# A change to a kernel

A Trainium2 kernel in Tile. Each change is traced through the code before it is run; then its result is given, and at the end why.

## The inputs

From the reference program:

~~~python
D_MODEL = 1024
BATCH = 1
SEQ = 256
DEPTH = 1
MEM_LEN = 256
DA_HEADS = 4
DA_HEAD_DIM = 64
DA_V_DIM = 2 * DA_HEAD_DIM
DA_QK_WIDTH = DA_HEADS * 2 * DA_HEAD_DIM
DA_WIDTH = DA_HEADS * DA_V_DIM
RW_HEADS = 4
RW_HEAD_DIM = 64
RW_WIDTH = RW_HEADS * RW_HEAD_DIM
RW_DECAY_LORA = 64
RW_AAA_LORA = 64
RW_GATE_LORA = 128
RW_COLS = 3 * RW_WIDTH + RW_DECAY_LORA + RW_AAA_LORA + RW_GATE_LORA
MEM_HEADS = 4
MEM_HEAD_DIM = 64
MEM_WIDTH = MEM_HEADS * MEM_HEAD_DIM
D_MIX = DA_WIDTH + RW_WIDTH + MEM_WIDTH
D_IN = 2 * DA_QK_WIDTH + DA_WIDTH + RW_COLS + MEM_WIDTH
Q_BLOCK = 128
N_GROUPS = 4
EXPERTS_PER_GROUP = 4
N_EXPERTS = N_GROUPS * EXPERTS_PER_GROUP
TOP_K_IN_GROUP = 2
D_EXPERT = 512
RMS_EPS = 1e-6
RW_GN_EPS = 64e-5
MASK_VALUE = -1e30
DEPTH_2 = 2
HEAD_DIM = 64
N_HEADS = D_MODEL // HEAD_DIM
A_HEADS = N_HEADS // 2
A_BRANCHES = ((128, 1), (512, 4), (2048, 16))
B_HEADS = N_HEADS - A_HEADS
B_Q_RANK = D_MODEL // 4
IDX_HEADS = 8
IDX_DIM = 32
TOPK_MAX = 256
def setup_inputs(seed=0):
    out = dict(first_inputs(seed))
    for name, value in second_inputs(seed + 1).items():
        if name != "x":
            out[name + "_2"] = value
    return out
def setup_inputs(seed=0):
    import zlib
    import numpy as np
    out = dict(_drawn_inputs(seed))
    spreads = {}
    factors = {'da_lambda_q2': 2.722,
     'da_lambda_k2': 22.514,
     'rw_w2': 22.561,
     'rw_k_k': 23.313,
     'rw_k_a': 3.92,
     'rw_gn_w': 18.435,
     'rw_gn_b': 29.231,
     'mem_norm': 7.357,
     'mem_q_norm': 7.652,
     'mem_k_norm': 8.0,
     'b_group_router': 15.965,
     'b_expert_router': 30.75,
     'final_g_2': 23.823,
     'hyb_cq_g_2': 49.007,
     'swa_sinks_2': 11.321,
     'da_q_norm': 8.0,
     'da_k_norm': 5.717,
     'da_lambda_q1': 46.376,
     'da_lambda_k1': 64.0,
     'da_subln': 6.274,
     'ffn_norm': 6.031,
     'norm_g_2': 2.695,
     'rel_bias_table_2': 3.867}
    for name, (base, spread) in spreads.items():
        noise = np.random.default_rng([zlib.crc32(name.encode()), seed]).standard_normal(out[name].shape)
        drawn = base * np.exp(spread * noise) if base else spread * noise
        out[name] = jnp.asarray(drawn.astype(out[name].dtype))
    for name, factor in factors.items():
        out[name] = (out[name] * factor).astype(out[name].dtype)
    return out
~~~

## The kernel

This version passes the check below. Parts that the changes do not touch are left out, as marked.

~~~python
import itertools
import math
from contextlib import ExitStack, contextmanager
import numpy as np
import concourse.bacc as _bacc
import concourse.bass as bass
import concourse.tile as _tile
from concourse import mybir
from concourse.bass_utils import run_bass_kernel_spmd as _run
F32 = mybir.dt.float32
F32R = mybir.dt.float32r
BF16 = mybir.dt.bfloat16
I32 = mybir.dt.int32
AF = mybir.ActivationFunctionType
OP = mybir.AluOpType
AX = mybir.AxisListType
PSUM = bass.MemoryType.PSUM
DRAM = bass.MemoryType.DRAM
# ... lines 19 to 24 stand in the diff
        nc = self.nc
        self.const = ctx.enter_context(tc.tile_pool(name="const", bufs=1))
        self.wk = ctx.enter_context(tc.tile_pool(name="wk", bufs=2))
        self.dram = ctx.enter_context(tc.tile_pool(name="dram", bufs=1, space=DRAM))
        self.raw0 = ctx.enter_context(tc.tile_pool(name="raw0", bufs=RAW))
        self.base = [self.raw0] * RAW
        self.wsp = ctx.enter_context(tc.tile_pool(name="wsp", bufs=NW))
        self.lend = ctx.enter_context(tc.tile_pool(name="lend", bufs=NV))
        self.ahead, self.nsc = [], 3
        self.n = 0
        self.setup()
    def nm(self, s):
        self.n += 1
        return f"{s}_{self.n}"
    @contextmanager
    def banks(self, **count):
        self.nbank = count
        with self.tc.tile_pool(name=self.nm("pp"), bufs=1, space=PSUM) as self.pp:
            yield
    def bank(self, tag):
        return self.pp.tile([128, 512], F32, name=self.nm(tag), tag=tag, bufs=self.nbank[tag])
    def acc(self):
        return self.bank("acc")
    def trp(self):
        return self.bank("tr")
    def rkb(self):
        return self.bank("rk")
    def setup(self):
        nc = self.nc
        self.ident = self.const.tile([128, 128], F32, name="ident")
# ... lines 55 to 65 left out
    def col(self, name, i=0, n=1):
        o = COLS[name][0]
        return self.cols[:, o + i:o + i + n]
    def load(self, src, pieces=1):
        if self.ahead:
            return self.ahead.pop(0)
        r = next(self.ring).tile([128, 4096], F32, name=self.nm("raw"), tag="raw")
        n = src.shape[-1] // pieces
        for i in range(0, src.shape[-1], n):
            self.nc.sync.dma_start(r[:, i:i + n], src[:, i:i + n])
        return r
    def split(self, x):
        nc = self.nc
        n = x.shape[-1]
        p = next(self.splits)
        hi, lo = (p.tile([128, 1024], F32, name=self.nm(z), tag=z).bitcast(F32R) for z in ("wh", "wl"))
        nc.scalar.copy(hi[:, :n], x)
        nc.vector.tensor_tensor(lo[:, :n], x, hi[:, :n].bitcast(F32), OP.subtract)
        return hi, lo
# ... lines 85 to 89 left out
    def rstd(self, ss, eps, out=None):
        r = self.wk.tile([128, ss.shape[-1]], F32, name=self.nm("rstd"), tag="rstd", bufs=8) if out is None else out
        self.nc.gpsimd.tensor_scalar(r, ss, eps, None, OP.add)
        self.nc.gpsimd.tensor_tensor(r, r, self.mhalf.to_broadcast(list(r.shape)), OP.pow)
# ... lines 94 to 99 left out
    def prep(self, h, gain, into=None):
# ... lines 101 to 103 left out
        def fill(t):
            for a in range(2):
# ... lines 106 to 113 left out
                g = self.col(gain, a * 4, 4)
                nc.vector.tensor_tensor(xf, p3, g.unsqueeze(2).to_broadcast([128, 4, 128]), OP.mult)
                nc.scalar.copy(dh, xf)
# ... lines 117 to 119 left out
    def proj2(self, w, ncol, xh, xl, first):
# ... lines 121 to 123 left out
        parts = [self.split(w[:, i * 1024:(i + 1) * 1024]) for i in range(8 * ncol // 1024)]
        def one(t, k):
            hi, lo = parts[k // kk]
# ... lines 127 to 139 left out
    def weights(self, extra, nsplit):
        with ExitStack() as st:
            pools = list(self.base)
            if extra:
                pools += [st.enter_context(self.tc.tile_pool(name=self.nm("raw"), bufs=extra))] * extra
# ... lines 145 to 155 left out
    def ffn(self, h, idx, x, follow):
# ... lines 157 to 160 left out
        wsrc = self.I[f"ffn{idx}"]
        for j in range(6):
            n = 512 if j < 5 else 256
            if j < 5:
                wg = self.load(wsrc[2 * j])
                g = self.proj2(wg, 512, xh, xl, j == 0)
                wu = self.load(wsrc[2 * j + 1])
                u = self.proj2(wu, 512, xh, xl, j == 0)
            else:
                wgu = self.load(wsrc[10])
                g = self.proj2(wgu[:, :2048], 256, xh, xl, False)
                u = self.proj2(wgu[:, 2048:], 256, xh, xl, False)
            for t in range(2):
# ... lines 174 to 182 left out
                nc.scalar.copy(dh, p3)
                nc.vector.tensor_sub(hl[:, 4 * j:4 * j + n // 128, t * 128:(t + 1) * 128], p3, dh.bitcast(F32))
        src = [wsrc[11 + b][:, :(4 if b < 5 else 2) * 1024] for b in range(6)]
        x, after = follow()
        list(self.project_back(src, hh, hl, h, range(22), TAIL[idx], after, scale=0.5))
        return x
    def bias_vectors(self):
        nc = self.nc
        oh = self.sb([1024], "bias_const")[:32, :2 * BL + 32]
        nc.scalar.dma_start(oh, self.I["bconst"])
        ps = self.trp()
        nc.tensor.matmul(ps[:32, :BL], oh[:, 2 * BL:], oh[:, :BL], start=True, stop=True)
        rows = oh[:, BL:2 * BL]
        nc.vector.tensor_add(rows, ps[:32, :BL], rows)
        self.bvec = self.dram.tile([32, BL], F32, name="bvec")
        nc.scalar.dma_start(self.bvec, rows)
    def load_bias(self, h0):
        b = self.ph.tile([128, 4, T], F32, name=self.nm("bias"), tag="bias", bufs=2)
        v = self.bvec
        src = bass.AP(v.tensor, v.offset + h0 * BL, [[1, 128], [BL, 4], [1, T]])
        self.nc.scalar.dma_start(b, src)
        return b
    def row_bc(self, cols):
# ... lines 206 to 210 left out
        nc.scalar.copy(bc, ps[:, :T])
        return bc
    def by_k(self, w, n, nk=8):
        kk = 1024 // n
        ps = [self.split(w[:, k * n:min(k + kk, nk) * n]) for k in range(0, nk, kk)]
# ... lines 216 to 220 left out
    def by_col(self, w, c, nk=8):
        hi, lo = self.split(w[:, c * nk * 128:(c + 1) * nk * 128])
# ... lines 223 to 237 left out
    def attn_scores(self, qT, kT, biases, sink=None, raw=False):
        nc, wk = self.nc, self.ph
        out, dens = [], []
        for e in range(2):
            r = slice(64 * e, 64 * e + 64)
            ps = self.acc()
            nc.tensor.matmul(ps[:, 0:128], qT[r, 0:128], kT[r, 0:128], start=True, stop=True)
            nc.tensor.matmul(ps[:, 128:384], qT[r, 128:256], kT[r, :], start=True, stop=True)
            s = wk.tile([128, 384], F32, name=self.nm("sc"), tag="sc", bufs=self.nsc)
            nm = wk.tile([128, 2], F32, name=self.nm("nm"), tag="nm", bufs=4)
# ... lines 248 to 258 left out
            if not raw:
                for b, sl in ((0, slice(0, 128)), (1, slice(128, 384))):
                    nc.vector.tensor_scalar(s[:, sl], s[:, sl], den[:, b:b + 1], None, OP.mult)
            out.append(s)
            dens.append(den)
        return (out, dens) if raw else out
    def attn_out(self, s2, v, vcol, oh, ol, j):
        nc, wk = self.nc, self.ph
        po = self.acc()
        for e in range(2):
            r = slice(64 * e, 64 * e + 64)
            pt = self.trp()
            for i in range(3):
                nc.tensor.transpose(pt[:, i * 128:(i + 1) * 128], s2[e][:, i * 128:(i + 1) * 128], self.ident)
            pT = wk.tile([128, 384], F32, name=self.nm("pT"), tag="pT", bufs=2)
            nc.scalar.copy(pT, pt[:, :384])
            c = vcol[e]
            nc.tensor.matmul(po[r, :T], v[0][:, c:c + 64], pT[:, :T], start=True, stop=False)
            nc.tensor.matmul(po[r, 128:T], v[1][:, c:c + 64], pT[:, T:], start=False, stop=True)
        nc.scalar.copy(oh[:, j, :], po[:, :T])
        nc.vector.tensor_sub(ol[:, j, :], po[:, :T], oh[:, j, :].bitcast(F32))
    def staggered(self, n, first, second, then=()):
        kept = first(0)
        then = iter(then)
        for j in range(n):
            ahead = first(j + 1) if j + 1 < n else next(then, None)
            second(j, kept)
            kept = ahead
        for _ in then:
            pass
    def project_back(self, wsrc, xh, xl, h, order, tail, after, scale=None, tags=("acc",) * 4):
        nc = self.nc
        y = [[self.bank(tags[2 * t + a]) for a in range(2)] for t in range(2)]
        order = list(order)
        parts = {}
        for b, src in enumerate(wsrc):
            wd = self.load(src)
            for i in sorted(range(src.shape[-1] // 1024), key=lambda i: order.index(4 * b + i)):
                parts[4 * b + i] = self.split(wd[:, i * 1024:(i + 1) * 1024])
        def one(t, k, a):
            ts = slice(t * 128, (t + 1) * 128)
            s = slice(a * 512, (a + 1) * 512)
            self.mm3(y[t][a], (xh[:, k, ts], xl[:, k, ts]), (parts[k][0][:, s], parts[k][1][:, s]), k == order[0],
                     k == order[-1])
        for k in order[:-tail]:
            for t in range(2):
                for a in range(2):
                    one(t, k, a)
        yield
        for t in range(2):
            for k in order[-tail:-1]:
                for a in range(2):
                    one(t, k, a)
            for a in range(2):
                one(t, order[-1], a)
                s = slice(a * 512, (a + 1) * 512)
                if scale is None:
                    nc.vector.tensor_add(h[t][:, s], y[t][a], h[t][:, s])
                else:
                    nc.vector.scalar_tensor_tensor(h[t][:, s], y[t][a], scale, h[t][:, s], OP.mult, OP.add)
            after(t)
    def o_tiles(self):
        return [self.ph.tile([128, 8, T], F32R, name=self.nm("o" + c), tag="o" + c, bufs=1) for c in "hl"]
    def evac_rows(self, ps, bc, scale, tag, bufs):
        x = self.ph.tile([128, T], F32, name=self.nm(tag), tag=tag, bufs=bufs)
        self.nc.vector.scalar_tensor_tensor(x, ps[:, :T], scale, bc, OP.mult, OP.mult)
        return x
    def head_bias(self, b, i):
        return b[:, i, 127::-1], b[:, i, ::-1]
    def swa(self, h, x, follow):
        W = self.I["swa"]
        xh, xl, rs = x
        kv = self.projN(self.by_k(self.load(self.I["swa_kv"]), 256), 0, 256, xh, xl, True)
        v = self.natural([ps[:, 128:] for ps in kv], self.pair(128, "vs0", "vs1"), rs)
        kT = [self.repeated_T([ps[:, 64 * g:64 * g + 64] for ps in kv], rs, "kT", 2) for g in range(2)]
        bc = self.row_bc(rs)
        oh, ol = self.o_tiles()
        raws, bias = {}, {}
        def first(j):
# ... lines 338 to 340 left out
            if c == 0:
                raws[g] = self.load(W[g])
            qT = self.evac_rows(self.projT(self.by_col(raws[g], c), xh, xl), bc, 0.125, "qT", 2)
            return self.attn_scores(qT, kT[g], [self.head_bias(bias[0], 2 * (j % 2) + e) for e in range(2)],
                                    self.col("sinks", 2 * j, 2))
        x, after = follow()
        self.staggered(8, first, lambda j, s2: self.attn_out(s2, v, [64 * (j // 4)] * 2, oh, ol, j),
                       self.project_back([W[2], W[3]], oh, ol, h, range(8), TAIL["swa"], after))
        return x
    def natural(self, ps, out, rs):
        for t in range(2):
            self.nc.scalar.activation(out[t], ps[t][:, :out[t].shape[-1]], AF.Copy, scale=rs[t])
        return out
    def repeated_T(self, ps, rs, tag, bufs):
        out = self.ph.tile([128, T], F32, name=self.nm(tag), tag=tag, bufs=bufs)
        pt = self.trp()
        n = ps[0].shape[-1]
# ... lines 358 to 366 left out
    def hyb(self, h, x, follow):
        nc, wk = self.nc, self.ph
        W = self.I["hyb"]
# ... lines 370 to 374 left out
        ps = self.projN(self.by_k(self.load(self.I["hyb_c"]), 296), 0, 296, xh, xl, True)
# ... lines 376 to 380 left out
        for t in range(2):
# ... lines 382 to 389 left out
            nc.vector.tensor_tensor(xf[:, :2], p3, self.col("cq_g", 0, 2).unsqueeze(2).to_broadcast([128, 2, 128]),
                                    OP.mult)
            ts = slice(t * 128, (t + 1) * 128)
            nc.scalar.copy(ch[:, :, ts], xf[:, :2])
            nc.vector.tensor_sub(cl[:, :, ts], xf[:, :2], ch[:, :, ts].bitcast(F32))
        v = {0: self.natural(self.projN(self.by_k(self.load(W[0]), 512), 0, 512, xh, xl),
# ... lines 396 to 399 left out
        def index():
            getq = self.by_k(self.load(self.I["hyb_q"]), 768, 2)
            qi = []
            for c in range(2):
                ps = self.projT(getq, ch, cl, 2, 512 + 128 * c)
                q = wk.tile([128, T], F32, name=self.nm("qi"), tag="qi", bufs=2)
                nc.scalar.copy(q, ps[:, :T])
                qi.append(q)
            for c in range(4):
                ps = self.projT(getq, ch, cl, 2, 128 * c)
                q = wk.tile([128, T], F32, name=self.nm("qb"), tag="qb", bufs=4)
                nc.scalar.activation(q, ps[:, :T], AF.Copy, scale=0.125)
                qb.append(q)
            score = None
            for hd in range(8):
                r = slice(32 * (hd % 4), 32 * (hd % 4) + 32)
                q = qi[hd // 4]
                ps = self.acc()
                nc.tensor.matmul(ps[:, 0:128], q[r, 0:128], kiT[r, 0:128], start=True, stop=True,
                                 tile_position=(32 * (hd % 4), 0))
                nc.tensor.matmul(ps[:, 128:384], q[r, 128:256], kiT[r, :], start=True, stop=True,
                                 tile_position=(32 * (hd % 4), 0))
                rl = wk.tile([128, 384], F32, name=self.nm("rl"), tag="sc", bufs=self.nsc)
                nc.scalar.activation(rl, ps[:, :384], AF.Relu)
                new = wk.tile([128, 384], F32, name=self.nm("score"), tag="score", bufs=3)
                for b, sl, cz in blocks:
                    nc.vector.scalar_tensor_tensor(new[:, sl], rl[:, sl], cw[b][:, 256 + hd:257 + hd],
                                                   cz if score is None else score[:, sl], OP.mult, OP.add)
                score = new
            for b, sl, _ in blocks:
                cur = score
                for it in range(8):
                    m8 = wk.tile([128, 8], F32, name=self.nm("m8"), tag="m8", bufs=2)
                    nc.vector.max(m8, cur[:, sl])
                    nxt = wk.tile([128, 384], F32, name=self.nm("rep"), tag="score", bufs=3)
                    nc.vector.match_replace(nxt[:, sl], m8, cur[:, sl], -3.0e38)
                    cur = nxt
                nc.vector.tensor_scalar(madd[:, sl], cur[:, sl], -2.0e38, -1.0e30, OP.is_gt, OP.mult)
        oh, ol = self.o_tiles()
        raws, bias = {}, {}
        def first(j):
            if j % 2 == 0:
                bias[0] = self.load_bias(2 * j)
            if j == 2:
                index()
            c = 2 * (j % 2)
            hb = [self.head_bias(bias[0], c + e) for e in range(2)]
            if j < 4:
                if j % 2 == 0:
                    raws[0] = self.load(W[1 + j // 2])
                qT = self.evac_rows(self.projT(self.by_col(raws[0], c), xh, xl), bc, 0.125, "qa", 2)
                kT = self.evac_rows(self.projT(self.by_col(raws[0], c + 1), xh, xl), bc, 1.0, "ka", 2)
                return self.attn_scores(qT, kT, hb)
            if j == 4:
                v[1] = self.natural(self.projN(self.by_k(self.load(W[3]), 512), 0, 512, xh, xl),
                                    self.pair(512, "ch", "cl"), rs)
                raws[0] = self.load(W[4])
            kT = self.evac_rows(self.projT(self.by_col(raws[0], j - 4), xh, xl), bc, 1.0, "ka", 2)
            bb = []
            for z in hb:
                t = wk.tile([128, 384], F32, name=self.nm("bb"), tag="bb", bufs=3)
                for (b, sl, _), zb in zip(blocks, z):
                    nc.gpsimd.tensor_tensor(t[:, sl], zb, madd[:, sl], OP.add)
                bb.append((t[:, :128], t[:, 128:]))
            return self.attn_scores(qb[j - 4], kT, bb)
        def second(j, s2):
            c = 128 * (j % 4)
            self.attn_out(s2, v[j // 4], [c, c + 64], oh, ol, j)
        x, after = follow()
        self.staggered(8, first, second,
                       self.project_back([W[5], W[6]], oh, ol, h, range(8), TAIL["hyb"], after))
        return x
    def mixers(self, x, more, follow):
        scratch, ph = ExitStack(), ExitStack()
        ph.enter_context(self.phase())
        self.rp = scratch.enter_context(self.tc.tile_pool(name="rp", bufs=2, side="right"))
        nc, wk = self.nc, self.ph
        self.c1 = self.rp.tile([128, NC1], F32, name="c1", tag="c1", bufs=1)
        self.cm = self.const.tile([128, NCM], F32, name="cm")
        (xh, xl, rs), fill = self.prep(x, "attn_g")
        fill(0)
        fill(1)
        bc = self.row_bc(rs)
        W = self.I["win"]
        nc.scalar.dma_start(self.cm, self.I["colsm"])
        half = lambda z: z.rearrange("p (k t) -> p k t", k=8).bitcast(F32R)
        def project(src, n, out, z=(xh, xl, rs)):
# ... lines 487 to 498 stand in the diff
            nc.sync.dma_start(mem[t], self.I["mem"][t * 128:(t + 1) * 128])
        m = next(self.ring).tile([128, 4096], F32, name="memT", tag="raw")
        xm, fill = self.prep(mem, "mem_g", (half(m[:, :2048]), half(m[:, 2048:])))
        fill(0)
# ... lines 503 to 522 stand in the diff
            for j in range(2):
                nc.tensor.transpose(ps[:, j * 128:j * 128 + 128], Y[:, 4 * t + 2 * j:4 * t + 2 * j + 2, :], self.ident)
            p3 = ps[:, :256].rearrange("p (j t) -> p j t", j=2)
            nc.scalar.copy(oh[:, 4:6, ts], p3)
# ... lines 527 to 532 stand in the diff
        pools = {"f": None, "w": self.wsp, "v": self.lend}
        for c, side in (("r", "right"), ("l", "left")):
            pools[c] = more.enter_context(self.tc.tile_pool(name=self.nm("half"), bufs=MOE_SLOTS.count(c), side=side))
        self.slots = [pools[c] for c in MOE_SLOTS]
        self.nsc = 4
        return logits
    def k1(self, name, i=0, n=None):
        o, w = COLS1[name]
        return self.c1[:, o + i:o + i + (w if n is None else n)]
    def sb(self, shape, tag, bufs=1, cls="a"):
        n = int(np.prod(shape))
        for size, count in CLASSES[cls]:
            if n <= size:
                pool = self.rp if cls == "r" else self.ph
                t = pool.tile([128, size], F32, name=self.nm(tag), tag=f"{cls}{size}", bufs=count)[:, :n]
                if len(shape) == 2:
                    return t.rearrange("p (a b) -> p a b", a=shape[0])
                if len(shape) == 3:
                    return t.rearrange("p (a b c) -> p a b c", a=shape[0], b=shape[1])
                return t
    def lent(self, tag):
        z = self.lend.tile([128, 1024], F32, name=self.nm("lent"), tag=tag)
        return [z[:, :512], z[:, 512:]]
    def rwkv_inputs(self, W, xh, xl, bc):
        nc = self.nc
        out = [self.sb([2, T], "mix", cls="r") for _ in range(4)]
        for n, i in enumerate(RW_ORDER):
            if n == 0:
                raw = self.load(W[0], 4)
                nc.sync.dma_start(self.c1, self.I["cols1"])
            elif n == 4:
                raw = self.load(W[1])
            ps = self.projT(self.by_col(raw, n % 4), xh, xl)
# ... lines 566 to 576 left out
    def rwkv(self, rw):
        nc = self.nc
        sb = lambda shape, tag, bufs=1: self.sb(shape, tag, cls="r")
# ... lines 580 to 585 left out
        half = sb([8], "half")
# ... lines 587 to 591 left out
        for src, bank, rows in ((zp, zp, slice(0, 64)), (ap, ap, slice(64, 128))):
# ... lines 593 to 597 left out
        (kk, a), (sg, invb), (sq, kn), (bo, N4) = self.lent("wh"), self.lent("wl"), two("sqkn"), two("boN4")
# ... lines 599 to 647 left out
        tiles = lambda z: [z[:, 0, :], z[:, 1, :]]
# ... lines 649 to 658 left out
        act.copy(bonus, bp[:, :8])
# ... lines 660 to 665 left out
        act.copy(g, gps.rearrange("p (i c) -> p i c", c=64))
# ... lines 667 to 671 left out
        (NN, N0T), (N2, N2T) = ([c8(z) for z in self.lent(tag)] for tag in ("wh", "wl"))
        XT, X = (sb([8, 64], z) for z in ("XT", "X"))
        hs = [slice(0, 4), slice(4, 8)]
        of = [(par, hp, e, slice(64 * par, 64 * par + 64), slice(64 * e, 64 * e + 64))
              for hp in range(2) for e in range(2) for par in range(2)]
        ck = lambda t, par: slice((2 * t + par) * 64, (2 * t + par) * 64 + 64)
        def against_kr(t, src, dst, banks):
            p3 = [b.rearrange("p (i t) -> p i t", i=4) for b in banks]
            for par, hp, e, cp, es in of:
                mm(p3[e][cp, 2 * t + hp, :], src[hp][es, ck(t, par)], KR[hp][es, :, ck(t, par)], start=True, stop=True)
            for e in range(2):
                vec.tensor_tensor(dst[:, 4 * t + e:4 * t + 4:2, :], p3[e][:, 2 * t:2 * t + 2, :], maskkr, OP.mult)
        def natural(src, dst, t, bank):
            for hp in range(2):
                s = (KR[hp][:, 0, t * 128:t * 128 + 128] if src is None else src[hp][:, t * 128:t * 128 + 128])
                o = (2 * t + hp) * 128
                tr(bank[:, o:o + 128], s, self.ident)
            act.copy(dst[:, hs[t], 0:64], bank[:, t * 256:t * 256 + 256].rearrange("p (i c) -> p i c", i=4))
# ... lines 690 to 710 left out
        for t in range(2):
            s = hs[t]
            act.copy(N2[:, s, :], chunks(t, b2, N0T, NN))
# ... lines 714 to 719 left out
        for t in range(2):
            s = hs[t]
            act.copy(N4[:, s, :], chunks(t, b4, N2T, N2))
# ... lines 723 to 733 left out
        for name, src in (("off16", v), ("off32", None), ("off64", nbT)):
            QT, G = (c8(z) for z in self.lent("wh"))
            bg, bx, bxt = self.rkb(), None if name == "off64" else self.rkb(), self.rkb()
            for t in range(2):
                s = hs[t]
                pool.tensor_tensor(QT[:, s, :], NT[:, s, :], m64(name), OP.mult)
                act.copy(G[:, s, :], chunks(t, bg, QT, X))
# ... lines 741 to 755 left out
            for t in range(2):
                natural(src, dst, t, bank)
            if name == "off32":
                bank = self.rkb()
                for t in range(2):
                    act.copy(KC[:, hs[t], 64:], chunks(t, bank, CR[:, :, 0:64], Vn))
# ... lines 762 to 768 left out
        for t in range(2):
# ... lines 770 to 774 left out
            act.copy(Z[:, hs[t], :], p3)
# ... lines 776 to 830 left out
        py, pe = self.rkb(), [self.rkb(), self.rkb()]
        for t in range(2):
# ... lines 833 to 839 left out
            act.copy(Y[:, s, :], p3)
# ... lines 841 to 870 left out
    def heads_T(self, xs, nj, gain, scale, tag):
        nc = self.nc
        out = self.sb([nj, T], tag, 1)
        for t in range(2):
            self.head_norm(xs[t], 2 * nj, xs[t])
            ps = self.trp()
            for j in range(nj):
                nc.tensor.transpose(ps[:, j * 128:j * 128 + 128], xs[t][:, j * 128:j * 128 + 128], self.ident)
            nc.vector.tensor_scalar(out[:, :, t * 128:t * 128 + 128],
                                    ps[:, :nj * 128].rearrange("p (j t) -> p j t", j=nj), gain, scale,
                                    OP.mult, OP.mult)
        return out
    def diff_consts(self):
        nc, sb = self.nc, self.sb
        pos = sb([2 + T], "pos").bitcast(I32)
        nc.scalar.dma_start(pos, self.I["pos"])
        lam = sb([256], "lam")
        nc.scalar.dma_start(lam, self.I["lam"])
        dist = sb([384], "dist")
        for b, sl, n in ((0, slice(0, 128), 128), (1, slice(128, 384), 256)):
            nc.vector.tensor_tensor(dist[:, sl], pos[:, b:b + 1].to_broadcast([128, n]), pos[:, 2:2 + n], OP.subtract)
            nc.gpsimd.affine_select(dist[:, sl], dist[:, sl], pattern=[[-1, n]], compare_op=OP.is_ge, fill=1.0e33,
                                    base=128 * b, channel_multiplier=1)
        ls = sb([2], "ls")
        lj = sb([64], "lj")
        for i in range(2):
            nc.vector.tensor_tensor_reduce(lj, lam[:, 128 * i:128 * i + 64], lam[:, 128 * i + 64:128 * i + 128], 1.0, 0.0,
                                           OP.mult, OP.add, ls[:, i:i + 1])
        nc.scalar.activation(ls, ls, AF.Exp)
        nlam = sb([1], "nlam")
        nc.vector.tensor_tensor(nlam, ls[:, 1:2], ls[:, 0:1], OP.subtract)
        nc.vector.tensor_scalar(nlam, nlam, -(0.8 - 0.6 * math.exp(0.0)), None, OP.add)
        return dist, nlam
    def diff_attn(self, qT, kT, v, dist, nlam, oh, ol):
        nc, sb = self.nc, self.sb
        parts = ((0, slice(0, 128)), (1, slice(128, 384)))
        po = [None, None]
        def first(h):
            bias = sb([384], "dbias", 2)
            nc.vector.tensor_scalar(bias, dist, -(2.0 ** (-8.0 * (h + 1) / 4)), None, OP.mult)
            bb = (bias[:, 0:128], bias[:, 128:])
            s, den = self.attn_scores(qT[:, h], kT[:, h], [bb, bb], raw=True)
            nc.vector.tensor_scalar(den[1], den[1], nlam, None, OP.mult)
            for b, sl in parts:
# ... lines 915 to 918 left out
        def second(h, s):
# ... lines 920 to 923 left out
            nc.scalar.copy(pT, pt[:, :384])
            hs = slice(128 * h, 128 * h + 128)
            if h == 0:
                po[:] = [self.acc(), self.acc()]
            nc.tensor.matmul(po[0][:, hs], pT[:, 0:128], v[0][:, hs], start=True, stop=True)
            nc.tensor.matmul(po[1][:, hs], pT[:, 128:256], v[0][:, hs], start=True, stop=False)
            nc.tensor.matmul(po[1][:, hs], pT[:, 256:384], v[1][:, hs], start=False, stop=True)
        self.staggered(4, first, second)
        for t in range(2):
            o = sb([512], "do", 1)
            nc.scalar.copy(o, po[t])
# ... lines 935 to 945 left out
            nc.vector.tensor_scalar(xf, ps.rearrange("p (h t) -> p h t", h=4), self.col("subln"),
                                    1.0 - (0.8 - 0.6 * math.exp(0.0)), OP.mult, OP.mult)
            ts = slice(t * 128, t * 128 + 128)
            nc.scalar.copy(oh[:, 0:4, ts], xf)
            nc.vector.tensor_sub(ol[:, 0:4, ts], xf, oh[:, 0:4, ts].bitcast(F32))
    def mem_attn(self, qT, kT, mkv, oh, ol):
        nc, sb = self.nc, self.sb
        def first(j):
            out = []
            for e in range(2):
                r = slice(64 * e, 64 * e + 64)
                ps = self.acc()
                s = sb([512], "ms", 4)
                nm, den = sb([2], "nm", 4), sb([2], "den", 4)
                for t in range(2):
                    sl = slice(t * 256, t * 256 + 256)
                    nc.tensor.matmul(ps[:, sl], qT[r, j, t * 128:t * 128 + 128], kT[r, j, :], start=True, stop=True)
                nc.vector.tensor_reduce(nm, ps.rearrange("p (t k) -> p t k", t=2), AX.X, OP.max, negate=True)
                for t in range(2):
                    sl = slice(t * 256, t * 256 + 256)
                    nc.scalar.activation(s[:, sl], ps[:, sl], AF.Exp, bias=nm[:, t:t + 1], accum_out=den[:, t:t + 1])
                nc.vector.reciprocal(den, den)
                for t in range(2):
                    sl = slice(t * 256, t * 256 + 256)
                    nc.vector.tensor_scalar(s[:, sl], s[:, sl], den[:, t:t + 1], None, OP.mult)
                out.append(s)
            return out
        def second(j, s2):
            po = self.acc()
            for e in range(2):
                r = slice(64 * e, 64 * e + 64)
                pt = self.trp()
                for kb in range(2):
                    for t in range(2):
                        nc.tensor.transpose(pt[:, kb * 256 + t * 128:kb * 256 + t * 128 + 128],
                                            s2[e][:, t * 256 + kb * 128:t * 256 + kb * 128 + 128], self.ident)
                pT = sb([512], "mpT", 2)
                nc.scalar.copy(pT, pt)
                c = 256 + 128 * j + 64 * e
# ... lines 985 to 992 stand in the diff
        L = self.const.tile([128, 2, 20], F32, name="L")
        rg = self.wk.tile([128, T], F32, name="rg", tag="bc", bufs=2)[:, :160].rearrange("p (k n) -> p k n", k=8)
        o = COLSM["router"][0]
        nc.gpsimd.tensor_tensor(rg, self.cm[:, o:o + 160].rearrange("p (k n) -> p k n", k=8),
                                self.col("moe_g", 0, 8).unsqueeze(2).to_broadcast([128, 8, 20]), OP.mult)
        rs = [None, None]
        def fill(t):
            hT = []
            for a in range(2):
                ps = self.trp()
                hT.append(self.wk.tile([128, 4, 128], F32, name=self.nm("hT"), tag="xf"))
                for i in range(4):
                    k = 4 * a + i
                    nc.tensor.transpose(ps[:, i * 128:i * 128 + 128], h[t][:, k * 128:k * 128 + 128], self.ident)
                nc.vector.tensor_copy(hT[a], ps.rearrange("p (k t) -> p k t", k=4))
            rs[t] = self.rms(h[t], D, 1.0 / 32)
            ps = self.acc()
            for k in range(8):
                nc.tensor.matmul(ps[:, :20], hT[k // 4][:, k % 4, :], rg[:, k, :], start=k == 0, stop=k == 7)
            o = COLSM["rbias"][0]
            nc.vector.scalar_tensor_tensor(L[:, t, :], ps[:, :20], rs[t], self.cm[:, o:o + 20], OP.mult, OP.add)
        return (L, rs), fill
    def moe(self, h, x):
        nc, wk = self.nc, self.ph
        mm, tr, tt = nc.tensor.matmul, nc.tensor.transpose, nc.vector.tensor_tensor
        cm = self.cm
        ck = lambda n: cm[:, COLSM[n][0]:COLSM[n][0] + COLSM[n][1]]
        st = lambda shape, tag, dt=F32: wk.tile([128] + shape, dt, name=self.nm(tag), tag=tag, bufs=1)
        bc = lambda z, *s: z.to_broadcast([128] + list(s))
# ... lines 1022 to 1028 left out
        for i, op in enumerate((OP.is_ge, OP.is_gt)):
# ... lines 1030 to 1048 left out
        for t in range(2):
            nc.scalar.copy(hx[t], h[t])
# ... lines 1051 to 1056 left out
        def gather(q, P):
            xe = self.wk.tile([128, 8, 256], F32, name=self.nm("xe"), tag="xl", bufs=1)
            for a in range(4):
                ps = self.trp()
                for i in range(2):
                    k = 2 * a + i
                    ks = slice(k * 128, k * 128 + 128)
                    for n, (part, t) in enumerate((z, t) for t in range(2) for z in (hx, hy)):
# ... lines 1065 to 1067 left out
                if a % 2:
                    for i in range(2):
                        k = 2 * a + i
                        nc.scalar.activation(xe[:, k, :], p3[:, i, :], AF.Copy, scale=self.col("moe_g", k))
                else:
                    tt(xe[:, 2 * a:2 * a + 2, :], p3, bc(self.col("moe_g", 2 * a, 2).unsqueeze(2), 2, 256), OP.mult)
# ... lines 1074 to 1114 left out
        W = self.I["moe"]
        slots = itertools.cycle(self.slots)
        def load(i, pieces=1):
            p = next(slots)
            cut = lambda r, o=0: [r[:, o:o + 1024], r[:, o + 1024:o + 2048]]
            if p is None:
                r = self.load(W[i], pieces)
                return cut(r), cut(r, 2048)
            out = []
            for j in range(2):
                p = next(slots) if j else p
                src = W[i][:, 2048 * j:2048 * j + 2048]
                if p in (self.wsp, self.lend):
                    r = [p.tile([128, 1024], F32, name=self.nm(z), tag=z) for z in ("wh", "wl")]
                    for z, c in zip(r, cut(src)):
                        nc.sync.dma_start(z, c)
                    out.append(r)
                else:
                    r = p.tile([128, 2048], F32, name=self.nm("half"), tag="half")
                    nc.sync.dma_start(r, src)
                    out.append(cut(r))
            return out
        y = [[self.acc(), self.acc()] for _ in range(2)]
        def slots_of(p):
# ... lines 1139 to 1145 left out
            nc.scalar.copy(PT, pt[:, :T])
# ... lines 1147 to 1152 left out
        def first(p):
# ... lines 1154 to 1157 left out
            for b in range(4):
                if b == 2:
                    PT, gate = slots_of(p)
                w = load(6 * p + b)
# ... lines 1162 to 1179 left out
            nc.scalar.copy(hT, pt)
            return hT, PT, gate
        def second(p, kept):
            hT, PT, gate = kept
            po = [self.trp(), self.trp()]
            for b in range(2):
                w = load(6 * p + 4 + b, 2 if p == 7 and b else 1)
                for i in range(2):
                    k = 2 * b + i
                    for a in range(2):
                        for e in range(2):
                            mm(po[a][e * 64:e * 64 + 64, :], hT[:, k * 128 + e * 64:k * 128 + e * 64 + 64],
# ... lines 1192 to 1194 left out
            for a in range(2):
                yf = self.wk.tile([128, 512], F32, name=self.nm("yf"), tag="xf")
                yh, yl = yr[:, 2 * a], yr[:, 2 * a + 1]
                nc.vector.tensor_scalar(yf, po[a], gate[:, 0:1], None, OP.mult)
                nc.scalar.copy(yh, yf)
# ... lines 1200 to 1209 left out
        x, after = follow()
# ... lines 1211 to 1216 left out
    def moe_overflow(self, h):
# ... lines 1218 to 1221 left out
        with tc.If(n > SLOTS, label="over", preferred_fallthrough_block=True):
            with tc.tile_pool(name="over", bufs=1) as p:
                xT = p.tile([128, 2, D], F32, name="oxT")
                for t in range(2):
                    hn = p.tile([128, D], F32, name=f"ohn{t}", tag="ohn")
                    nc.vector.tensor_scalar(hn, h[t], rs[t], None, OP.mult)
                    for a in range(2):
# ... lines 1229 to 1232 left out
                        nc.vector.tensor_tensor(
                            xT[:, t, a * 512:a * 512 + 512].rearrange("p (k t) -> p k t", k=4),
                            ps.rearrange("p (k t) -> p k t", k=4),
                            self.col("moe_g", 4 * a, 4).unsqueeze(2).to_broadcast([128, 4, 128]), OP.mult)
                ps = [self.acc(), self.acc()]
                with tc.For_i(0, 8) as pair:
                    for e in range(2):
                        w = []
                        for b in range(6):
                            wj = p.tile([128, 2048], F32, name=f"ow{e}{b}", tag=f"ow{b}")
                            src = self.I["moe"][bass.ds(pair * 6 + b, 1)].rearrange("a p n -> (a p) n")
                            nc.sync.dma_start(wj.rearrange("p (i n) -> p i n", i=2),
                                                src.rearrange("p (i e n) -> p i e n", i=2, e=2)[:, :, e, :])
# ... lines 1246 to 1248 left out
                        for t in range(2):
# ... lines 1250 to 1255 left out
                            hd = p.tile([128, 512], F32, name=f"oh{e}{t}", tag="oh")
# ... lines 1257 to 1264 left out
                            for a in range(2):
                                po = ps[a]
                                for k in range(4):
                                    o = (k % 2) * 1024 + a * 512
                                    mm(po, hT[:, k * 128:k * 128 + 128], w[4 + k // 2][:, o:o + 512], start=k == 0,
                                       stop=k == 3)
                                s = slice(a * 512, a * 512 + 512)
                                nc.vector.scalar_tensor_tensor(h[t][:, s], po, gate[:, t, :], h[t][:, s],
                                                               OP.mult, OP.add)
    def final(self, h, fg, out):
        nc = self.nc
        def fill(t):
# ... lines 1277 to 1280 left out
            for a, s in enumerate(halves):
# ... lines 1282 to 1287 left out
            for a, s in enumerate(halves):
# ... lines 1289 to 1294 left out
    def front(self, h):
# ... lines 1296 to 1301 left out
            self.ctx.enter_context(self.banks(acc=6, tr=2))
            with self.phase():
                y = self.moe(h, x)
        self.room(self.wk, 16)
        ahead = [self.load(self.I["ffn0"][0], 2)]
        self.moe_overflow(h)
        return y, ahead
    def run(self, out):
        nc = self.nc
        h = self.new_h()
        y, ahead = self.front(h)
        with self.weights(1, NV):
            self.ahead = ahead
            x = self.add(h, y, lambda: self.prep(h, "ffn_g0"))
            with self.phase():
                x = self.ffn(h, 0, x, lambda: self.prep(h, "hyb_g"))
            with self.phase():
                x = self.hyb(h, x, lambda: self.prep(h, "ffn_g1"))
            with self.phase():
                x = self.ffn(h, 1, x, lambda: self.prep(h, "ffn_g2"))
            with self.phase():
                x = self.ffn(h, 2, x, lambda: self.prep(h, "swa_g"))
            with self.phase():
                x = self.swa(h, x, lambda: self.prep(h, "ffn_g3"))
            with self.phase():
                fg = self.ph.tile([128, D], F32, name="fg", bufs=1)
                nc.scalar.dma_start(fg, self.I["final_g"])
                self.ffn(h, 3, x, lambda: self.final(h, fg, out))
SLOTS = 64
# ... lines 1331 to 1337 stand in the diff
NCM = 0
for _n, _w in (("router", 160), ("rbias", 20), ("ahead", 32), ("iota", 64), ("tri", 128), ("ones", 128)):
    COLSM[_n] = (NCM, _w)
    NCM += _w
# ... lines 1342 to 1348 stand in the diff
    COLS[name] = (NCOL, n)
    NCOL += n
for _i in range(4):
    _add(f"ffn_g{_i}", 8)
_add("hyb_g", 8)
_add("cq_g", 2)
for _n in ("attn_g", "mem_g", "moe_g"):
    _add(_n, 8)
_add("swa_g", 8)
_add("sinks", 16)
for _n in ("daq_g", "dak_g", "subln", "memq_g", "memk_g"):
    _add(_n, 1)
COLS1 = {}
NC1 = 0
for _n, _w in (("mu", 8), ("wa0k", 6), ("kk_g", 2), ("rk_g", 2), ("bsel", 2), ("wa2", 256), ("g2", 256), ("gn_w", 256),
               ("gn_b", 256), ("maskkr", 128), ("low8", 64), ("bd8", 64), ("eye", 64), ("off16", 64), ("off32", 64),
               ("off64", 64), ("keep", 260)):
    COLS1[_n] = (NC1, _w)
    NC1 += _w
def _blk(w, c0, n):
    k = w.shape[0] // 128
    return w[:, c0:c0 + n].reshape(k, 128, n).transpose(1, 0, 2).reshape(128, k * n)
def _cols(*ws):
    return np.concatenate([_blk(w, c, 128) for w in ws for c in range(0, w.shape[1], 128)], 1)
def pack_ffn(w1, w3, w2):
    out = []
    for j in range(5):
        out.append(_blk(w1, 512 * j, 512))
        out.append(_blk(w3, 512 * j, 512))
# ... lines 1378 to 1398 left out
def cols1(X):
    c = np.zeros((128, NC1), np.float32)
    def put(name, arr):
# ... lines 1402 to 1405 left out
        assert arr.shape == (128, n), (name, arr.shape)
# ... lines 1407 to 1429 left out
def pack(X):
# ... lines 1431 to 1433 left out
    def put(name, arr):
        o, n = COLS[name]
        assert arr.shape[1] == n, (name, arr.shape)
        c[:arr.shape[0], o:o + n] = arr
# ... lines 1438 to 1451 left out
    qa, ka, va, cq, kb, vb, ki, wi = np.split(w, np.cumsum([512, 512, 512, 256, 512, 512, 32]), axis=1)
# ... lines 1453 to 1460 left out
    put("daq_g", colvec(X["da_q_norm"][0]))
    put("dak_g", colvec(X["da_k_norm"][0]))
# ... lines 1463 to 1495 left out
    for p in range(8):
        gu = [np.concatenate([X["w_e_gate"][0, e], X["w_e_up"][0, e]], 1) for e in (2 * p, 2 * p + 1)]
        dn = [X["w_e_down"][0, e] for e in (2 * p, 2 * p + 1)]
        for ws in (gu, dn):
            blocks += [np.concatenate([w[c + 128 * i:c + 128 * i + 128] for i in range(2) for w in ws], 1)
                       for c in range(0, ws[0].shape[0], 256)]
# ... lines 1502 to 1507 left out
def kernel(**inputs):
    arrays = {k: np.ascontiguousarray(v) for k, v in pack(inputs).items()}
    nc = _bacc.Bacc("TRN2", target_bir_lowering=False, num_devices=1, dynamic_dma_scratch_size=512)
    I = {k: nc.dram_tensor(f"in_{k}", list(v.shape), mybir.dt.from_np(v.dtype), kind="ExternalInput").ap()
# ... lines 1512 to 1517 left out
~~~

## The check

Each version is built for the chip and then run in the instruction-level simulator with its race detector on. The run must end, and the outputs must be finite and agree with the reference within bounds. A version can fail by a data race, a semaphore race, a deadlock, NaN or inf, wrong values, a read of memory that it has not written, or a refusal by the build. The simulator fills memory that was never written with NaN and refuses most reads of bytes that still belong to an earlier tile. Tile gives a tile its slot at its first write; tiles of one tag take their slots in the order in which the code first writes them, while other ready work may be reordered; a deadlock over slots is found when the kernel is built.

## Change 1, to the kernel above

~~~diff
--- before.py
+++ after.py
@@ -19,6 +19,13 @@
 T = 256
 D = 1024
 RAW = 3
+class Joined:
+    def __init__(self, a, b):
+        self.a, self.b = a, b
+    def __getitem__(self, at):
+        p, k, t = at
+        n = self.a.shape[1]
+        return self.a[p, k, t] if k < n else self.b[p, k - n, t]
 class Net:
     def __init__(self, ctx, tc, I):
         self.ctx, self.tc, self.nc, self.I = ctx, tc, tc.nc, I
@@ -487,12 +494,6 @@
             return self.natural(self.projN(self.by_k(self.load(src), n), 0, n, z[0], z[1]), out, z[2])
         rwkv = self.rwkv(self.rwkv_inputs(W, xh, xl, bc))
         next(rwkv)
-        dist, nlam = self.diff_consts()
-        k = project(W[3], 512, self.lent("wl"))
-        next(rwkv)
-        self.bias_vectors()
-        q = project(W[2], 512, self.lent("wh"))
-        next(rwkv)
         m = next(self.ring).tile([128, 4096], F32, name="mem", tag="raw")
         mem = [m[:, :D], m[:, D:2 * D]]
         for t in range(2):
@@ -503,20 +504,27 @@
         fill(1)
         mkv = project(self.I["memkv"], 512, [self.sb([512], "mkv") for _ in range(2)], xm)
         next(rwkv)
-        kT = self.heads_T(k, 4, self.col("dak_g"), 1.0, "dkT")
-        qT = self.heads_T(q, 4, self.col("daq_g"), 0.125, "dqT")
-        next(rwkv)
         qm = project(self.I["win_m"], 256, [self.sb([256], "mq") for _ in range(2)])
         mqT = self.heads_T(qm, 2, self.col("memq_g"), 0.125, "mqT")
-        next(rwkv)
         mkT = self.heads_T([z[:, :256] for z in mkv], 2, self.col("memk_g"), 1.0, "mkT")
         next(rwkv)
+        dist, nlam = self.diff_consts()
+        self.bias_vectors()
+        om = [wk.tile([128, 2, T], F32R, name=self.nm("om"), tag=n, bufs=1) for n in ("mh", "ml")]
+        k = project(W[3], 512, self.lent("wl"))
+        self.mem_attn(mqT, mkT, mkv, *om)
+        next(rwkv)
+        q = project(W[2], 512, self.lent("wh"))
+        kT = self.heads_T(k, 4, self.col("dak_g"), 1.0, "dkT")
+        next(rwkv)
+        qT = self.heads_T(q, 4, self.col("daq_g"), 0.125, "dqT")
         v = project(W[4], 512, [self.sb([512], "dv") for _ in range(2)])
+        next(rwkv)
+        next(rwkv)
         oh, ol = (self.wk.tile([128, 8, T], F32R, name=self.nm("o"), tag=n, bufs=1) for n in ("xh", "xl"))
         self.diff_attn(qT, kT, v, dist, nlam, oh, ol)
         Y = list(rwkv)[-1]
         scratch.close()
-        self.mem_attn(mqT, mkT, mkv, oh, ol)
         for t in range(2):
             ps = self.trp()
             ts = slice(t * 128, t * 128 + 128)
@@ -527,6 +535,7 @@
             nc.vector.tensor_sub(ol[:, 4:6, ts], p3, oh[:, 4:6, ts].bitcast(F32))
         W = self.I["wout"]
         logits, after = follow()
+        oh, ol = (Joined(z[:, :6, :], m) for z, m in zip((oh, ol), om))
         list(self.project_back([W[0], W[1]], oh, ol, x, MIX_ORDER, TAIL["mix"], after,
                                tags=("acc", "acc", "rk", "rk")))
         ph.close()
@@ -985,8 +994,8 @@
                 for kb in range(2):
                     nc.tensor.matmul(po[r, :T], mkv[kb][:, c:c + 64], pT[:, kb * 256:kb * 256 + 256],
                                      start=kb == 0, stop=kb == 1)
-            nc.scalar.copy(oh[:, 6 + j, :], po[:, :T])
-            nc.vector.tensor_sub(ol[:, 6 + j, :], po[:, :T], oh[:, 6 + j, :].bitcast(F32))
+            nc.scalar.copy(oh[:, j, :], po[:, :T])
+            nc.vector.tensor_sub(ol[:, j, :], po[:, :T], oh[:, j, :].bitcast(F32))
         self.staggered(2, first, second)
     def logits(self, h):
         nc = self.nc
@@ -1331,7 +1340,7 @@
 NW = 3
 NV = 2
 MOE_SLOTS = "fvvrrrrrllllwffww"
-MIX_ORDER = (0, 1, 2, 3, 6, 7, 4, 5)
+MIX_ORDER = (6, 7, 0, 1, 2, 3, 4, 5)
 TAIL = {"mix": 2, 0: 5, "hyb": 5, 1: 4, 2: 2, "swa": 3, 3: 4}
 RW_ORDER = (6, 2, 3, 0, 1, 4, 5, 7)
 COLSM = {}
@@ -1342,7 +1351,7 @@
 COLS = {}
 NCOL = 0
 CLASSES = {"r": ((8, 8), (128, 2), (260, 4), (512, 7), (1024, 5)),
-           "a": ((8, 12), (128, 1), (260, 2), (384, 3), (512, 7), (1024, 2))}
+           "a": ((8, 12), (128, 1), (260, 2), (384, 3), (512, 12), (1024, 2))}
 BL = 384
 def _add(name, n):
     global NCOL
~~~

### Trace

1. The diff, in order.
 - `Joined` is a new view class: index k goes to `a` when k < n, else to `b` at k - n.
 - In `mixers`, the blocks for dist, k, q, kT and qT move after the memory part. `om` gives two new tiles of tags `mh` and `ml` in `self.ph`. `mem_attn` moves from after `scratch.close()` to before the fourth-to-last `next(rwkv)`.
 - Before `project_back`, `oh, ol` become `Joined`.
 - `mem_attn` writes index j instead of 6 + j.
 - `MIX_ORDER` goes from (0,1,2,3,6,7,4,5) to (6,7,0,1,2,3,4,5).
 - Class "a" size 512 goes from 7 to 12 slots.

2. `Joined`. `z[:, :6, :]` has shape [128, 6, T], so n = 6. `project_back` reads `xh[:, k, ts]`: k = 0 and 5 reach the old tile, k = 6 and 7 reach `m[:, 0]` and `m[:, 1]`. `mem_attn` runs `staggered(2, ...)` and writes `oh[:, j, :]` and `ol[:, j, :]` for j = 0, 1, so both planes of `om` are written. `diff_attn` writes 0:4 and the Y loop 4:6. Planes 6 and 7 of the `xh`/`xl` tiles stay unwritten, and no printed read now reaches them. Closed.

3. Generator count. Old advances: one after the inputs, then after k, q, mkv, kT/qT, mqT and mkT, making 7. New: one after the inputs, then after mkv, mkT, `mem_attn` and kT, then two after v, making 7. `list(rwkv)[-1]` still meets the same remainder. Closed.

4. Names before reads. `mem_attn(mqT, mkT, mkv, *om)` comes after all three are built. `k` is built before `heads_T(k...)`, `q` before `heads_T(q...)`, and `dist, nlam` before `diff_attn`. `self.bvec` is written by `bias_vectors` and read in later phases. Closed.

5. Class "a" slots. For 512, the printed lines up to the end of `mem_attn` give: mkv takes 2, mqT 1, mkT 1, `ms` 4 (j = 0, 1 by e = 0, 1), `mpT` 4. That is 12 on the printed lines. dv0 and dv1 then need a release, and `ms` and `mpT` are released inside `mem_attn`, so their slots come free. For 1024: `bias_const`, dkT and dqT share 2 slots; `bias_const` ends with the DMA into `bvec`, so dqT can follow. For 260: mq0, mq1, then pos and lam, and mq ends at mqT. Closed.

6. `lend` tags. Does moving q make a ring with rwkv's `wh` tiles? q is held from its projection to `heads_T(q...)`, with one `next(rwkv)` between. The positions of the yields are left out, so the tiles that fall in that chunk cannot be named. Ready work of other tags may be reordered, so no cycle follows from the printed lines. Not decided.

7. Space. 5 more tiles of 2,048 bytes and two `om` tiles of 2 × 256 × 4 = 2,048 bytes give 14,336 bytes per partition more. The total rests on left-out pools and cannot be formed.

8. `MIX_ORDER`. The question is whether splits and matmuls still take the parts in one order. The lines are `for b, src in enumerate(wsrc)` and `sorted(range(...), key=lambda i: order.index(4 * b + i))`. The sort acts only inside one block.
 - Block 0 (parts 0 to 3): indices in the order are 2, 3, 4, 5, so the splits are 0, 1, 2, 3.
 - Block 1 (parts 4 to 7): 6 and 7 have indices 0 and 1, 4 and 5 have 6 and 7, so the splits are 6, 7, 4, 5.
 The split order is 0,1,2,3,6,7,4,5. With the old order the matmuls ran the same way. Now they run 6,7,0,1,2,3,4,5.

9. Which matmul can free a slot? Part 6 carries the start flag (`k == order[0]`) on all four banks `y[t][a]`. Parts 0 to 3 accumulate into those same banks after it, and after 7. The Trainium skill's page on PSUM has the first matmul of a group clear the written bits and the rest add, and its page on Tile gives two TensorE instructions on one bank of a tensor queue order, so those accumulations cannot be moved ahead of 6 and 7. Thus the slots of parts 0 to 3 stay held until the matmuls of 6 and 7 have run.

10. How many split slots are there? `split` takes `p = next(self.splits)` and one tile each of tags `wh` and `wl`, in pool `wsp` (bufs = `NW` = 3) or `lend` (bufs = `NV` = 2). The body of `weights` that builds the iterator is left out, as is the argument in `front`. The two pools named for this shape hold at most 3 + 2 = 5 tiles per tag.
 - With 3: splits 0, 1, 2 fill `wsp`. Split 3 needs one of them released; part 0's matmul waits for 6; split 6 is first written after split 3 on the same tag. Cycle.
 - With 5, cycled as three `wsp` then two `lend` from an aligned start: 0, 1, 2 in `wsp`, 3 and 6 in `lend`. Part 6 can run. Split 7 then goes to `wsp`, full of 0, 1, 2, all waiting behind 7. Cycle.
 - With 5 and a start such that 0 and 6 share `lend`, 6 could free a slot for 7. That phase is the only escape, and `rwkv` borrows `lend` through `lent` throughout this phase, which makes the 3-slot case the likelier.

11. Does anything in the order of loads break the ring? Both `W[0]` and `W[1]` fit the raw ring of `RAW` = 3, so raw tiles are not the limit. The code writes split 3 before split 6 on one tag, and tiles of one tag are first written in that order, so split 6 cannot overtake it. The ring stays closed.

12. Weighing. Views, names, yields and the counted class slots close; space and the `lend` order stay unformed. The reversed order between blocks puts up to six part splits before the first release where at most five slots are named. It does not depend on timing: every schedule meets it apart from one phase of the iterator. The forecast is a slot deadlock in `project_back` of the mixers, found when the kernel is built.

Verdict before the run: it deadlocks (chance of passing: 9 in 100).

### Result

The version deadlocked.

~~~text
DeadlockException: Deadlock detected!
Tile wl_479_2562 (needed by I-2564, InstDMACopy from kernel.py::1139) is waiting for a slot of tag 'wl' of pool 'lend' (bufs=2); all of that tag's slots are held by wl_430_2328, wl_432_2332.
Tile wh_478_2561 (needed by I-2563, InstDMACopy from kernel.py::1139) is waiting for a slot of tag 'wh' of pool 'lend' (bufs=2); all of that tag's slots are held by wh_429_2327, wh_431_2331.
Tile raw_456_2441 (needed by I-2442, InstDMACopy from kernel.py::82) is waiting for a slot of tag 'raw' of pool 'raw0' (bufs=3); all of that tag's slots are held by raw_354_1987, raw_363_2005, raw_428_2317.
Tile wh_361_2001 (needed by I-2003, InstTensorCopy from kernel.py::89) is waiting for a slot of tag 'wh' of pool 'wsp' (bufs=3); all of that tag's slots are held by wh_355_1989, wh_357_1993, wh_359_1997.
Tile half_485_2588 (needed by I-2589, InstDMACopy from kernel.py::1143) is waiting for a slot of tag 'half' of pool 'half_388' (bufs=5); all of that tag's slots are held by half_436_2354, half_437_2356, half_438_2366, half_439_2368, half_446_2392.
If the tiles on a line above must be live at the same time, raise bufs= for their tag or give some of them another tag.
  line 1523, in kernel: with _tile.TileContext(nc, schedule_with_timeline_sim=True) as tc, ExitStack() as ctx:
~~~

## Trying a fix

Steps 8 to 11 found this, in the 3-slot case of step 10. `wh_355`, `wh_357` and `wh_359` are parts 0 to 2 in `wsp`; `wh_361`, part 3, waits. The repair must split in `order`, across blocks too; restoring `MIX_ORDER` would drop the memory-first order.

~~~diff
--- before.py
+++ after.py
@@ -298,9 +298,10 @@
         y = [[self.bank(tags[2 * t + a]) for a in range(2)] for t in range(2)]
         order = list(order)
-        parts = {}
-        for b, src in enumerate(wsrc):
-            wd = self.load(src)
-            for i in sorted(range(src.shape[-1] // 1024), key=lambda i: order.index(4 * b + i)):
-                parts[4 * b + i] = self.split(wd[:, i * 1024:(i + 1) * 1024])
+        parts, wd = {}, {}
+        for k in order:
+            b, i = divmod(k, 4)
+            if b not in wd:
+                wd[b] = self.load(wsrc[b])
+            parts[k] = self.split(wd[b][:, i * 1024:(i + 1) * 1024])
         def one(t, k, a):
             ts = slice(t * 128, (t + 1) * 128)
~~~

Splits now run 6, 7, 0, 1, 2, 3, 4, 5, as the matmuls do, so part 6 runs and frees its slot for part 1. The tail keeps only parts 4 and 5, two of three slots. `W[1]` stays in its raw tile until part 5 is split, beside `W[0]`: two of three raw slots. Callers with `range(8)` and `range(22)` keep their loads and splits. A later slot cycle in `moe` or an unformed space total remains possible, though no message line names one. Chance of passing: 85 in 100.

The patched version passed the check.

The run confirms that splitting in `order` ends the ring with `MIX_ORDER` memory-first; it was not made on a chip. The patch cures the fault, adds no order that the matmuls lack, and gives up no part of the change. "must split in `order`" is too strong, even with memory first: splits in the order 6, 7, 4, 5, 0, 1, 2, 3 would also end this ring with three slots, since 6 and 7 release, 4 and 5 keep two, and the third passes through parts 0 to 3. That `wsp` alone serves these splits rests on left-out lines, which the message's names make likely.

## Why change 1 failed

The rule comes from Tile's first-write order together with the code: with one tag and three slots, operand tiles have to be first written in an order in which, whenever the next one finds the slots full, one of the held tiles can still be released. Matmul order follows `order`, and its first part starts the sums on all four banks. Before the change the split order equalled the matmul order, which protected the same lines. The `raw`, `lend` and `half` waits are likely downstream.

On a chip. The build stops while the instructions are being ordered, so no program exists and nothing reaches a chip.

The trace in hindsight. The forecast was right. Steps 8, 9 and 11 decided it, with the 3-slot case of step 10 that the message confirms. False in step 10: "That phase is the only escape". Five cycled slots also escape when part 0 lands in the second or third `wsp` place, since part 6 then shares `wsp` and frees a slot for 7. Also step 10: "throughout this phase"; `list(rwkv)[-1]` drains the generator before `project_back`. False in step 12: "up to six part splits before the first release"; part 6 can release after five, so with five slots the outcome depends on where the cycle starts. Step 12's "apart from one phase of the iterator" repeats the false count of escapes. The pool choice rested on left-out lines; the message settles it for the blocked split. Steps 6 and 7 were left open by the trace; the patched version keeps those lines as they are and passed, so the space fits and the moved `q` makes no ring over `lend`.

To carry over. When a change reorders a matmul accumulation, list the order in which the operand tiles of one tag are first written beside the order in which the matmuls release them, and compare the lead with that pool's slot count.
